# A change to a kernel

A Trainium2 kernel in Tile. Each change is traced through the code before it is run; then its result is given, and at the end why.

## The inputs

From the reference program:

~~~python
D_MODEL = 1024
BATCH = 1
SEQ = 512
DEPTH = 1
CHUNK = 64
MAX_STREAM_CHUNKS = 64
POOL_WINDOWS = (2, 4, 8, 16)
POOL_GROUPS = len(POOL_WINDOWS)
D_POOL = D_MODEL // 2
POOL_GW = D_POOL // POOL_GROUPS
D_CONV = D_MODEL // 2
CONV_WIDTH = 31
N_HEADS = 8
QK_NOPE = 64
QK_ROPE = 32
V_HEAD = 64
Q_LORA = 384
KV_LORA = 256
ROPE_THETA = 10000.0
Q_BLOCK = 128
N_BRANCH = 3
OFF_CONV = D_POOL
OFF_Q = OFF_CONV + 2 * D_CONV
OFF_KV = OFF_Q + Q_LORA
OFF_KR = OFF_KV + KV_LORA
OFF_GATE = OFF_KR + QK_ROPE
D_IN = OFF_GATE + N_BRANCH * D_MODEL
IN_SPLITS = (OFF_CONV, OFF_Q, OFF_KV, OFF_KR, OFF_GATE)
N_EXPERTS = 16
N_GROUPS = 4
EXPERTS_PER_GROUP = N_EXPERTS // N_GROUPS
TOPK_GROUPS = 1
TOP_K = 2
D_EXPERT = 512
MOE_BLOCK = 128
D_PLE = 256
DEEPNORM_ALPHA = (2 * DEPTH) ** 0.25
DEEPNORM_BETA = (8 * DEPTH) ** -0.25
LN_EPS = 1e-5
RMS_EPS = 1e-6
kernel_name = 'hybrid_pool_conv_mla_moe_deepnorm'
~~~

The reference program's inputs, by name, type and shape:

~~~text
x: float32 [1, 512, 1024]
p: float32 [1, 1, 512, 256]
positions: int32 [1, 512]
ln_in_g: float32 [1024]
ln_in_b: float32 [1024]
w_in: float32 [1, 1024, 5280]
b_gate: float32 [1, 3, 1024]
pool_w: float32 [1, 4, 128, 128]
pool_scale: float32 [1, 512]
pool_proj: float32 [1, 512, 1024]
conv_dw: float32 [1, 31, 512]
conv_b: float32 [1, 512]
conv_ln_g: float32 [1, 512]
conv_ln_b: float32 [1, 512]
conv_proj: float32 [1, 512, 1024]
q_norm_g: float32 [1, 384]
w_uq: float32 [1, 384, 768]
kv_norm_g: float32 [1, 256]
w_ukv: float32 [1, 256, 1024]
mla_proj: float32 [1, 512, 1024]
w_out: float32 [1, 1024, 1024]
ln1_g: float32 [1, 1024]
ln1_b: float32 [1, 1024]
w_router: float32 [1024, 16]
router_bias: float32 [16]
exp_w_up: float32 [1, 16, 1024, 1024]
exp_w_down: float32 [1, 16, 512, 1024]
ple_proj: float32 [1, 256, 1024]
ple_gate: float32 [1, 1024, 1024]
ln2_g: float32 [1, 1024]
ln2_b: float32 [1, 1024]
~~~

## The kernel

This version passes the check below. Parts that the changes do not touch are left out, as marked.

~~~python
import itertools
import math
from collections import deque
from contextlib import ExitStack
import concourse.bass as bass
import concourse.tile as tile
from concourse import mybir
from concourse._compat import with_exitstack
from concourse.masks import make_identity
F32 = mybir.dt.float32
F32R = mybir.dt.float32r
BF = mybir.dt.bfloat16
I32 = mybir.dt.int32
AF = mybir.ActivationFunctionType
OP = mybir.AluOpType
AX = mybir.AxisListType
PSUM = bass.MemoryType.PSUM
DRAM = bass.MemoryType.DRAM
P = 128
T = 512
D = 1024
KD = D // P
NT = T // P
NH = 8
E = 16
F = 512
CW = 31
ALPHA = 2.0 ** 0.25
LN_EPS = 1e-5
RMS_EPS = 1e-6
OFF_CONV = 512
OFF_Q = 1536
OFF_GATE = 2208
D_IN = 5280
SCALE = 96 ** -0.5
NEG = -1e30
NU = 13
NV = 10
NR2 = 0
NR3 = 4
NP2 = 3
NP3 = 2
LA = 3
UA = 3
NR = 8
NS = 6
PLE_AT = (1, 3)
def sl(i, n=P):
    return slice(i * n, (i + 1) * n)
@with_exitstack
def trunk_kernel(ctx: ExitStack, tc: tile.TileContext, a, out, dbg=None):
    nc = tc.nc
    dbg = dbg or {}
    def pool(stack, name, side="left", **kw):
        return stack.enter_context(tc.tile_pool(name=name, bufs=1, side=side, reuse_waits="tile", **kw))
    const = pool(ctx, "const")
    small = pool(ctx, "small")
    ring = pool(ctx, "ring")
    psum = pool(ctx, "psum", space=PSUM)
    dram = pool(ctx, "dram", space=DRAM)
    mix, mrg, late, late2 = ExitStack(), ExitStack(), ExitStack(), ExitStack()
    pers = pool(ctx, "pers")
    gen = pool(mix, "gen")
    right = pool(mrg, "right", side="right")
    h_d = dram.tile([T, D], F32, name="h_d")
    h1_d = dram.tile([T, D], F32, name="h1_d")
    mg_d = dram.tile([D, T], F32, name="mg_d")
    th_d = dram.tile([D, T], F32, name="th_d")
    acc_d = dram.tile([T + P, D], F32, name="acc_d")
    def unit(name, shape, dt=F32R):
        return gen.tile([P] + list(shape), dt, name=name, tag="u", bufs=NU)
    def punit(name, shape, dt=F32R):
        return pers.tile([P] + list(shape), dt, name=name, tag="v", bufs=NV)
    def runit(name, shape, dt=F32R):
        return right.tile([P] + list(shape), dt, name=name, tag="r", bufs=NR)
    def wide(name, n=T, dt=F32):
        return gen.tile([P, n], dt, name=name, tag="s", bufs=NS)
    def keep2k(name, n=T, dt=F32):
        return gen.tile([P, n], dt, name=name, tag="zc", bufs=6)
    def tiny(name, n, bufs=3, dt=F32):
        return small.tile([P, n], dt, name=name, bufs=bufs)
    def acc(name):
        return psum.tile([P, 512], F32, name=name, tag="acc", bufs=4)
    def trp(name, dt=F32):
        return psum.tile([P, 512], dt, name=name, tag="tr", bufs=2)
    def rows(v, i0, n):
        return bass.AP(tensor=v.tensor, offset=v.offset + i0 * P, ap=[[P, n], [1, P]])
    def bcast(v, off, n):
        return bass.AP(tensor=v.tensor, offset=v.offset + off, ap=[[0, P], [1, n]])
    def tok(v, tt, n, w):
        return bass.AP(tensor=v.tensor, offset=v.offset + tt * P * w, ap=[[w, P], [1, n]])
    def wsrc(v, off, ld, nk, ncol):
        return bass.AP(tensor=v.tensor, offset=v.offset + off, ap=[[ld, P], [P * ld, nk], [1, ncol]])
    def split(raw, hi, lo, scale=None):
        if scale is None:
            nc.scalar.activation(hi, raw, AF.Copy)
            nc.vector.tensor_tensor(out=lo, in0=raw, in1=hi.bitcast(F32), op=OP.subtract)
        else:
            nc.scalar.activation(hi, raw, AF.Copy, scale=scale)
            nc.vector.scalar_tensor_tensor(out=lo, in0=raw, scalar=scale, in1=hi.bitcast(F32),
                                           op0=OP.mult, op1=OP.subtract)
    def mm3(o, lhs, rhs, first, last):
        nc.tensor.matmul(o, lhs[0], rhs[0], start=first, stop=False)
        nc.tensor.matmul(o, lhs[0], rhs[1], start=False, stop=False)
        nc.tensor.matmul(o, lhs[1], rhs[0], start=False, stop=last)
    ALL = slice(None)
    def pair(hl, *idx):
        return hl[0][idx], hl[1][idx]
    chunks = []
    ready = {}
    def want(key, name, off, ld, nk, ncol, alloc=None, gains=None):
        chunks.append((key, name, off, ld, nk, ncol, alloc, gains))
    raws = []
    emitted = [0]
    def raw_tile(key, shape):
        return gen.tile([P] + shape, F32, name="raw", tag="raw", bufs=3)
    def next_hl(nk, ncol):
        return [ring.tile([P, nk, ncol], F32R, name=n, tag=n, bufs=3) for n in ("whi", "wlo")]
    def emit_raw():
        key, name, off, ld, nk, ncol = chunks[len(raws)][:6]
        raw = raw_tile(key, [nk, ncol])
        nc.sync.dma_start(raw, wsrc(a[name], off, ld, nk, ncol))
        raws.append(raw)
    def emit_chunk():
        i = emitted[0]
        emitted[0] += 1
        key, alloc, gains = chunks[i][0], chunks[i][6], chunks[i][7]
        while len(raws) <= i:
            emit_raw()
        raw = raws[i]
        nk, ncol = raw.shape[1:]
        hl = (alloc or next_hl)(nk, ncol)
        if gains is None:
            split(raw, hl[0], hl[1])
        else:
            for k in range(nk):
                split(raw[:, k, :], hl[0][:, k, :], hl[1][:, k, :], vcol(*gains[k]))
        ready[key] = hl
    def take(key, ahead=2):
        i = next(i for i, c in enumerate(chunks) if c[0] == key)
        while emitted[0] < min(i + 1 + ahead, half_chunks):
            emit_chunk()
        while len(raws) < min(i + 4, half_chunks):
            emit_raw()
        return ready.pop(key)
    def junk(n):
        return gen.tile([P, D], BF, name="jk", tag="fa", bufs=1)[:, :n]
# ... lines 148 to 161 left out
    def layer_norm(x, g, b, parts=1):
        nm, rs = layer_stats(x, D)
        w = D // parts
        nc.vector.scalar_tensor_tensor(out=x[:, :w], in0=x[:, :w], scalar=nm, in1=g[:, :w], op0=OP.add, op1=OP.mult)
        for i in range(parts):
            c = sl(i, w)
            if i:
                nc.vector.scalar_tensor_tensor(out=x[:, c], in0=x[:, c], scalar=nm, in1=g[:, c],
                                               op0=OP.add, op1=OP.mult)
            nc.vector.scalar_tensor_tensor(out=x[:, c], in0=x[:, c], scalar=rs, in1=b[:, c],
                                           op0=OP.mult, op1=OP.add)
    def load_gb(g, b, alloc):
        r = []
        for n, v in (("lng", g), ("lnb", b)):
            t = alloc(n, [D], F32)
            nc.sync.dma_start(t, bcast(v, 0, D))
            r.append(t)
        return r
    def dump(name, tt, src):
        if name in dbg:
            nc.gpsimd.dma_start(dbg[name][sl(tt), :], src)
    xt = []
    def load_x(tt):
        x = punit("xt", [D], F32)
        nc.sync.dma_start(x, tok(a["x"], tt, D, D))
        xt.append(x)
    load_x(0)
    gb_in = load_gb(a["ln_in_g"], a["ln_in_b"], punit)
    for tt in range(1, NT):
        load_x(tt)
    ident = const.tile([P, P], F32, name="ident")
    make_identity(nc, ident)
    mhalf = const.tile([P, 8], F32, name="mhalf")
    nc.vector.memset(mhalf, -0.5)
    warm = small.tile([P, 1], F32, name="warm", bufs=1)
# ... lines 197 to 208 left out
    def want_qkv(hf):
        want(("uq", hf, 0), "w_uq", 384 * hf, 768, 2, 384, gains=[("q_norm_g", 0), ("q_norm_g", 1)])
        want(("uq", hf, 1), "w_uq", 384 * hf + 2 * P * 768, 768, 1, 384, gains=[("q_norm_g", 2)])
        want(("ukv", hf), "w_ukv", 512 * hf, D, 2, 512, gains=[("kv_norm_g", 0), ("kv_norm_g", 1)])
    def want_gates(br, proj):
        for m in range(KD):
            want(("gl", br, m), "w_in", OFF_GATE + br * D + P * m, D_IN, KD, P)
            if proj and m % 2 == 0:
                want(("pj", br, m // 2), proj, P * m, D, 4, 256)
# ... lines 218 to 226 left out
    for n in range(2):
        for q in range(4):
            want(("wo", n, q), "w_out", 2 * q * P * D + 512 * n, D, 2, 512)
    def want_ple(q):
        for j in range(2):
            want(("pg", q, j), "ple_gate", 256 * q + 4 * j * P * D, D, 4, 256)
        want(("pp", q), "ple_proj", 256 * q, D, 2, 256)
    def want_expert(part, e, n):
        nk = 4 if part == "xu" else 2
        for q in range(nk):
            want((part, e, n, q), {"xu": "exp_w_up", "xd": "exp_w_down"}[part],
                 e * 2 * nk * P * D + 2 * q * P * D + 512 * n, D, 2, 512)
    want_ple(0)
    want_ple(1)
    want_expert("xu", 0, 0)
    for e in range(E):
        want_expert("xu", e, 1)
        if e + 1 < E:
            want_expert("xu", e + 1, 0)
        for n in range(2):
            want_expert("xd", e, n)
        if e in PLE_AT:
            want_ple(2 + PLE_AT.index(e))
    def new_T(name, alloc):
        return [[alloc(f"{name}{s}{q}", [2, T]) for q in range(KD // 2)] for s in range(2)]
    def kT_of(hl, k, cols):
        return hl[0][k // 2][:, k % 2, cols], hl[1][k // 2][:, k % 2, cols]
    def transpose_split(src, tt, hl):
        for q in range(4):
            pp = trp("tp")
            for k in range(2):
                nc.tensor.transpose(pp[:, sl(k)], src[:, sl(2 * q + k)], ident)
            split(pp[:, :256].rearrange("p (k c) -> p k c", k=2), hl[0][q][:, :, sl(tt)], hl[1][q][:, :, sl(tt)])
    hT = new_T("hT", unit)
    for tt in range(NT):
# ... lines 262 to 264 left out
        transpose_split(xt[tt], tt, hT)
    def w_in_tile(o, w, cols=ALL):
        for k in range(KD):
            mm3(o[:, cols], pair(w, ALL, k, ALL), kT_of(hT, k, cols), k == 0, k == KD - 1)
# ... lines 269 to 271 left out
    first = {}
    for key in (("ca", 0), ("cg", 0), ("ca", 1)):
        first[key] = (acc("c0"), take(key))
# ... lines 275 to 277 left out
    vr = gen.tile([64, P], F32, name="vr", tag="s", bufs=NS)
# ... lines 279 to 286 left out
    dwr = gen.tile([32, 512], F32, name="dwr", tag="s", bufs=NS)
    nc.sync.dma_start(dwr[:CW, :], bass.AP(tensor=a["conv_dw"].tensor, offset=a["conv_dw"].offset,
                                              ap=[[512, CW], [1, 512]]))
    pos_i = gen.tile([P, NT], I32, name="pos_i", bufs=1)
    nc.sync.dma_start(pos_i, bass.AP(tensor=a["positions"].tensor, offset=a["positions"].offset,
                                       ap=[[1, P], [P, NT]]))
    vec = gen.tile([P, nvec], F32, name="vec", bufs=1)
# ... lines 294 to 296 left out
    vhalf = gen.tile([P, nvec], F32, name="vhalf", bufs=1)
    nc.vector.tensor_scalar(vhalf, vec, 0.5, None, op0=OP.mult)
    dw = gen.tile([P, 4, 32], F32, name="dw", bufs=1)
# ... lines 300 to 304 left out
    def vcol(name, i, half=False):
        c = vo[name] + i
        return (vhalf if half else vec)[:, c:c + 1]
    def conv_tile(key):
        if key in first:
            return first[key][0]
        ps = acc("c1")
        w_in_tile(ps, take(key))
        return ps
    for m in range(4):
        pa = conv_tile(("ca", m))
        pg = conv_tile(("cg", m))
        th = wide("th")
        nc.scalar.activation(th, pg, AF.Tanh, scale=0.5)
# ... lines 319 to 334 left out
    def tap(n):
        for _ in range(n):
            next(tap_it, None)
    def conv_norm():
        nrm = []
        for tt in range(NT):
# ... lines 341 to 362 left out
    def zero_acc(zr):
        nc.gpsimd.memset(zr, 0.0)
        for i in range(NT + 1):
            nc.gpsimd.dma_start(acc_d[sl(i), :].rearrange("p (n c) -> p n c", n=2),
                                zr[:, None, :].to_broadcast([P, 2, 512]))
    zero_acc(wide("zr"))
    posf = gen.tile([P, NT], F32, name="posf", bufs=1)
    nc.vector.tensor_copy(posf, pos_i)
    invf = gen.tile([P, 16], F32, name="invf", bufs=1)
    for j in range(16):
        nc.gpsimd.memset(invf[:, j:j + 1], float(10000.0 ** (-j / 16.0)))
    ang = gen.tile([P, NT, 16], F32, name="ang", bufs=1)
    for tt in range(NT):
        nc.vector.tensor_scalar(ang[:, tt, :], invf, posf[:, tt:tt + 1], None, op0=OP.mult)
    cs = gen.tile([P, 2, NT, 16], F32, name="cs", bufs=1)
# ... lines 378 to 381 left out
    for s, (turn, lag) in enumerate(((0.25, 0.5 * math.pi), (0.0, 0.0))):
        kk = gen.tile([P, NT, 16], F32, name="kk", bufs=2)
        nc.vector.tensor_scalar(kk, ang, 1.0 / (2.0 * math.pi), turn, op0=OP.mult, op1=OP.add)
        nc.vector.tensor_scalar(kk, kk, magic, magic, op0=OP.add, op1=OP.subtract)
        rr = gen.tile([P, NT, 16], F32, name="rr", bufs=2)
# ... lines 387 to 393 left out
    cos2 = gen.tile([P, NT, 2, 16], F32, name="cos2", bufs=1)
    sin2 = gen.tile([P, NT, 2, 16], F32, name="sin2", bufs=1)
# ... lines 396 to 399 left out
    def rope(o, x, tt, n):
        c = cos2[:, tt:tt + 1]
        s = sin2[:, tt:tt + 1]
        if n > 1:
            c = c.to_broadcast([P, n, 2, 16])
            s = s.to_broadcast([P, n, 2, 16])
        ta = gen.tile([P, n, 2, 16], F32, name="ropea", tag=f"ropea{n}", bufs=2)
        tb = gen.tile([P, n, 2, 16], F32, name="ropeb", tag=f"ropeb{n}", bufs=2)
        nc.vector.tensor_tensor(out=ta, in0=x, in1=c, op=OP.mult)
        nc.vector.tensor_tensor(out=tb, in0=x, in1=s, op=OP.mult)
        nc.vector.tensor_tensor(out=o[:, :, 0, :], in0=ta[:, :, 0, :], in1=tb[:, :, 1, :], op=OP.add)
        nc.vector.tensor_tensor(out=o[:, :, 1, :], in0=ta[:, :, 1, :], in1=tb[:, :, 0, :], op=OP.add)
    rcnt = gen.tile([P, 16], F32, name="rcnt", bufs=1)
# ... lines 413 to 418 left out
    krot = gen.tile([P, NT, 1, 2, 16], F32, name="krot", bufs=1)
# ... lines 420 to 440 left out
    def latents_T(tt, latq, latk):
        for k in range(5):
            pp = trp("tl")
            src = latq[:, sl(k)] if k < 3 else latk[:, sl(k - 3)]
            nc.tensor.transpose(pp[:, :P], src, ident)
            split(pp[:, :P], cT[k][:, 0, sl(tt)], cT[k][:, 1, sl(tt)])
    for tt in range(NT):
# ... lines 448 to 470 left out
    def pool_map(g):
        ps = acc("pg")
        mm3(ps, pair(pw, ALL, g, ALL), (mh[0][g // 2][:, g % 2, :], mh[1][g // 2][:, g % 2, :]), True, True)
        split(ps, pm[0][g // 2][:, g % 2, :], pm[1][g // 2][:, g % 2, :], vcol("pool_scale", g))
# ... lines 475 to 505 left out
        def heads_T(tt, qa, ka):
            for src, dst in ((qa, qT), (ka, kT)):
                for j in range(2):
                    pp = trp("tqk")
                    for h in range(2):
                        nc.tensor.transpose(pp[:96, sl(h)], src[:, 2 * j + h, :], ident)
                    split(pp[:96, :256].rearrange("p (h c) -> p h c", h=2), dst[j][0][:96, :, sl(tt)],
                          dst[j][1][:96, :, sl(tt)])
        for tt in range(NT):
# ... lines 515 to 518 left out
    def attend(t, h, qp):
# ... lines 520 to 524 left out
        if j == 0 and qp == 0:
            fas[h // 2] = gen.tile([P, T], F32, name="fa", tag="fa", bufs=1)
        fa = fas[h // 2]
        nk = 2 * qp + 2
        ph = [[gen.tile([P, 2, 256], F32R, name=f"pT{s}", tag="pt", bufs=5) for s in range(2)] for _ in range(qp + 1)]
        for s in range(2):
            nc.gpsimd.memset(ph[qp][s][:, 1, 0:P].bitcast(F32), 0.0)
        for qb in (2 * qp, 2 * qp + 1):
            n = P * (qb + 1)
            nn = max(n, 256)
            ps = psum.tile([P, 512], F32, name="sc", tag="sc", bufs=2)
# ... lines 536 to 555 left out
        po = psum.tile([P, 512], F32, name="po", tag="sc", bufs=2)
# ... lines 557 to 569 left out
    def gate(br, m):
        ps = acc("gl")
        w_in_tile(ps, take(("gl", br, m)))
        th = wide("th")
        nc.scalar.activation(th, ps, AF.Tanh, scale=0.5, bias=vcol("b_gate", br * KD + m, True))
        return th
    wp = {}
    def project(br, m, src, th, part):
        if m % 2 == 0:
            wp[br] = take(("pj", br, m // 2))
        py = acc("y")
        for k in range(4):
            mm3(py, pair(wp[br], ALL, k, sl(m % 2)), (src(0, k), src(1, k)), k == 0, k == 3)
        nc.vector.scalar_tensor_tensor(out=th, in0=th, scalar=1.0, in1=py, op0=OP.add, op1=OP.mult)
        if part:
            pt_ = wide("part")
            nc.gpsimd.dma_start(pt_, mg_d[sl(m), :])
            nc.vector.tensor_tensor(out=th, in0=th, in1=pt_, op=OP.add)
# ... lines 588 to 592 left out
        th = gate(0, m)
# ... lines 594 to 599 left out
        th = gate(1, m)
# ... lines 601 to 604 left out
        th = gate(2, m)
# ... lines 606 to 612 left out
        th = wide("thc")
# ... lines 614 to 616 left out
        nc.scalar.activation(hi, th, AF.Copy, scale=0.5)
# ... lines 618 to 621 left out
    manual.enter_context(tc.manual_schedule())
    resid = pool(ctx, "resid")
    moe = pool(ctx, "moe")
    lateA = pool(late, "lateA")
    res = pool(late2, "res")
    def lunit(name, shape, dt=F32R):
        return lateA.tile([P] + list(shape), dt, name=name, bufs=1)
    def wide(name, n=T, dt=F32):
        return moe.tile([P, n], dt, name=name, tag="s", bufs=3)
    def junk(n):
        return moe.tile([P, D], BF, name="jk", tag="s", bufs=3)[:, :n]
    def rt(n, *s, dt=F32):
        return moe.tile([P] + list(s), dt, name=n, bufs=1)
    raw_slots = deque([(pers, "v", NV)] * NV + [(moe, "mr2", NR2)] * NR2)
    hl_slots = deque([(ring, ("whi", "wlo"), 3)] * 3 + [(res, ("rhi", "rlo"), NP2)] * NP2)
    def raw_tile(key, shape):
        pl, tag, n = raw_slots[0]
        raw_slots.rotate(-1)
        return pl.tile([P] + shape, F32, name="raw", tag=tag, bufs=n)
    def next_hl(nk, ncol):
        pl, tags, n = hl_slots[0]
        hl_slots.rotate(-1)
        return [pl.tile([P, nk, ncol], F32R, name=t, tag=t, bufs=n) for t in tags]
    def prefetch():
        while len(raws) < min(emitted[0] + len(raw_slots), len(chunks)):
            emit_raw()
    def take(key, ahead=None):
        i = next(i for i, c in enumerate(chunks) if c[0] == key)
        while emitted[0] < min(i + 1 + (LA if ahead is None else ahead), len(chunks)):
            emit_chunk()
            prefetch()
        return ready.pop(key)
    def gather(si, xg):
        nc.gpsimd.indirect_dma_start(out=xg, out_offset=None, in_=h1_d[:, :],
                                     in_offset=bass.IndirectOffsetOnAxis(ap=si, axis=0),
                                     bounds_check=T - 1, oob_is_err=False)
        return xg
    def advance(n):
        for _ in range(n):
            emit_chunk()
            prefetch()
    first_raws = emitted[0] + 8
    while len(raws) < first_raws:
        emit_raw()
    h1 = []
    for tt in range(NT):
        h1.append(resid.tile([P, D], F32, name=f"h1{tt}", bufs=1))
        nc.gpsimd.dma_start(h1[tt], h_d[sl(tt), :])
    gb1 = load_gb(a["ln1_g"], a["ln1_b"], lambda n, s_, dt: res.tile([P] + s_, dt, name=n, bufs=1))
    rw = rt("rw", KD, E)
    nc.sync.dma_start(rw, wsrc(a["w_router"], 0, E, KD, E))
    pt = [wide(f"pt{j}").rearrange("p (t c) -> p t c", t=2) for j in range(2)]
    for j in range(2):
        nc.sync.dma_start(pt[j], bass.AP(tensor=a["p"].tensor, offset=a["p"].offset + j * 2 * P * 256,
                                         ap=[[256, P], [P * 256, 2], [1, 256]]))
    rbias = rt("rbias", E)
    nc.sync.dma_start(rbias, bcast(a["router_bias"], 0, E))
    prefetch()
    h1T = [lunit(f"h1T{s_}", [KD, T]) for s_ in range(2)]
    pT = [lunit(f"pT{s_}", [2, T]) for s_ in range(2)]
# ... lines 682 to 696 left out
    def w_out_tiles(n, q, tt, w):
        for k in range(2):
            mm3(ps[n, tt], kT_of(mT, 2 * q + k, sl(tt)), pair(w, ALL, k, ALL), q == 0 and k == 0, q == 3 and k == 1)
    s1 = rt("s1h", NT, 2)
    def w_out_done(n, tt):
        hr = h1[tt][:, sl(n, 512)]
        nc.vector.scalar_tensor_tensor(out=hr, in0=hr, scalar=ALPHA, in1=ps[n, tt], op0=OP.mult, op1=OP.add,
                                       accum_out=s1[:, tt, n:n + 1])
    for tt in range(NT):
        ps[0, tt] = acc("wo")
    for q in range(4):
        w = take(("wo", 0, q))
        for tt in range(NT):
            w_out_tiles(0, q, tt, w)
        if q == 1:
            rwh, rwl = rt("rwh", KD, E, dt=F32R), rt("rwl", KD, E, dt=F32R)
            split(rw, rwh, rwl)
            for k in range(2):
# ... lines 715 to 717 left out
                nc.scalar.activation(pT[0][:, k, :], pp, AF.Copy, scale=0.5)
                nc.vector.scalar_tensor_tensor(out=pT[1][:, k, :], in0=pp, scalar=0.5, in1=pT[0][:, k, :].bitcast(F32),
                                               op0=OP.mult, op1=OP.subtract)
    for tt in range(NT):
        w_out_done(0, tt)
    w2 = [take(("wo", 1, q), 3 - q) for q in range(4)]
    advance(2)
    plg = acc("lg")[:, :NT * E]
    aff = rt("aff", NT, E)
    stats = {}
    def norm_sums(tt):
        w_out_done(1, tt)
        nm = tiny("nm", 1)
        nc.vector.tensor_scalar(nm, s1[:, tt, 0:1], s1[:, tt, 1:2], -1.0 / D, op0=OP.add, op1=OP.mult)
        s2 = tiny("s2", 1)
        nc.scalar.activation(junk(D), h1[tt], AF.Square, bias=nm, accum_out=s2)
        return nm, s2
    def norm_scale(tt, nm, s2):
        nc.vector.scalar_tensor_tensor(out=h1[tt], in0=h1[tt], scalar=nm, in1=gb1[0], op0=OP.add, op1=OP.mult)
        ve = tiny("ve", 1)
        nc.vector.tensor_scalar(ve, s2, 1.0 / D, LN_EPS, op0=OP.mult, op1=OP.add)
        rs = tiny("rs", 1)
        nc.gpsimd.tensor_tensor(out=rs, in0=ve, in1=mhalf[:, :1], op=OP.pow)
        nc.vector.scalar_tensor_tensor(out=h1[tt], in0=h1[tt], scalar=rs, in1=gb1[1], op0=OP.mult, op1=OP.add)
        nc.gpsimd.dma_start(h1_d[sl(tt), :], h1[tt])
        dump("h1", tt, h1[tt])
    def h1_T(tt):
        for q in range(2):
            pp = trp("tp")
            for k in range(4):
                nc.tensor.transpose(pp[:, sl(k)], h1[tt][:, sl(4 * q + k)], ident)
            split(pp.rearrange("p (k c) -> p k c", k=4), h1T[0][:, sl(q, 4), sl(tt)], h1T[1][:, sl(q, 4), sl(tt)])
    def logits(tt):
        for k in range(KD):
            mm3(plg[:, sl(tt, E)], (h1T[0][:, k, sl(tt)], h1T[1][:, k, sl(tt)]), (rwh[:, k, :], rwl[:, k, :]),
                k == 0, k == KD - 1)
    pw_ = {}
    def ple_weights(q):
        for j in range(2):
            pw_[q, j] = take(("pg", q, j), 0)
        pw_[q, 2] = take(("pp", q), 0)
    def ple_mm(q, tt):
        pg = acc("plg")[:, :256]
        for k in range(KD):
            mm3(pg, (h1T[0][:, k, sl(tt)], h1T[1][:, k, sl(tt)]), pair(pw_[q, k // 4], ALL, k % 4, ALL),
                k == 0, k == KD - 1)
        pe = acc("pe")[:, :256]
        for k in range(2):
            mm3(pe, (pT[0][:, k, sl(tt)], pT[1][:, k, sl(tt)]), pair(pw_[q, 2], ALL, k, ALL), k == 0, k == 1)
        th = moe.tile([P, 256], F32, name="eth", bufs=3)
        nc.scalar.activation(th, pg, AF.Tanh, scale=0.5)
        return q, tt, th, pe
    def ple_add(q, tt, th, pe):
        nc.vector.scalar_tensor_tensor(out=th, in0=th, scalar=1.0, in1=pe, op0=OP.add, op1=OP.mult)
        hr = h1[tt][:, sl(q, 256)]
        nc.vector.scalar_tensor_tensor(out=hr, in0=hr, scalar=ALPHA, in1=th, op0=OP.mult, op1=OP.add)
    def w_out_row(tt, qs):
        for q in qs:
            if q == 0:
                ps[1, tt] = psum.tile([P, 512], F32, name="wo", tag="sc", bufs=2)
            w_out_tiles(1, q, tt, w2[q])
# ... lines 779 to 782 left out
    w_out_row(2, range(1))
    h1_T(0)
    norm_scale(1, *n1)
    w_out_row(2, range(1, 4))
    n1 = norm_sums(2)
    logits(0)
    w_out_row(3, range(1))
    h1_T(1)
    norm_scale(2, *n1)
    w_out_row(3, range(1, 4))
    advance(1)
    norm_scale(3, *norm_sums(3))
    mrg.close()
    logits(1)
    ple_weights(0)
    e0 = ple_mm(0, 0)
    h1_T(2)
    ple_add(*e0)
    e0 = ple_mm(0, 1)
    h1_T(3)
    logits(2)
    ple_add(*e0)
    e0 = ple_mm(0, 2)
    ple_weights(1)
    logits(3)
    nc.scalar.activation(aff.rearrange("p t e -> p (t e)"), plg, AF.Tanh, scale=0.5)
    ple_add(*e0)
    e3 = ple_mm(0, 3)
    f0 = ple_mm(1, 0)
    nc.vector.tensor_scalar(aff, aff, 1.0, 0.5, op0=OP.add, op1=OP.mult)
    sel = rt("sel", NT, E)
    nc.vector.tensor_tensor(out=sel, in0=aff, in1=rbias[:, None, :].to_broadcast([P, NT, E]), op=OP.add)
    s4 = sel.rearrange("p t (g e) -> p (t g) e", e=4)
    pr6 = rt("pr6", NT * 4, 6)
# ... lines 817 to 821 left out
    def first_max(v, n, name, o=None):
        mx = rt(name + "m", NT)
        nc.vector.tensor_reduce(out=mx, in_=v, axis=AX.X, op=OP.max)
        if o is None:
            o = rt(name, NT, n)
        nc.vector.tensor_tensor(out=o, in0=v, in1=mx[:, :, None].to_broadcast([P, NT, n]), op=OP.is_equal)
        nc.vector.tensor_tensor(out=o, in0=o, in1=desc[:, None, :n].to_broadcast([P, NT, n]), op=OP.mult)
        nc.vector.tensor_reduce(out=mx, in_=o, axis=AX.X, op=OP.max)
        nc.vector.tensor_tensor(out=o, in0=desc[:, None, :n].to_broadcast([P, NT, n]),
                                in1=mx[:, :, None].to_broadcast([P, NT, n]), op=OP.is_equal)
        return o
    kept = first_max(gs, 4, "keep")
    selm = rt("selm", NT, E)
    sm4 = selm.rearrange("p t (g e) -> p (t g) e", e=4)
    def per_expert(v):
        return v.rearrange("p t g -> p (t g)")[:, :, None].to_broadcast([P, NT * 4, 4])
    nc.vector.tensor_tensor(out=sm4, in0=s4, in1=per_expert(kept), op=OP.mult)
    off = rt("off", NT, 4)
    nc.vector.tensor_scalar(off, kept, 1.0, 1e30, op0=OP.subtract, op1=OP.mult)
    nc.vector.tensor_tensor(out=sm4, in0=sm4, in1=per_expert(off), op=OP.add)
    rv = [rt(f"rv{c}", NT, 3, E) for c in range(2)]
    oh = [rv[c][:, :, 2, :] for c in range(2)]
# ... lines 844 to 846 left out
    first_max(selm2, E, "oh1", oh[1])
# ... lines 848 to 850 left out
    for tt in range(NT):
        o = pps[:, sl(tt, E)]
        for t2 in range(tt + 1):
            nc.tensor.matmul(o, tri if t2 == tt else ones, ohb[:, t2, :], start=t2 == 0, stop=t2 == tt)
    f1 = ple_mm(1, 1)
    wts = rt("wts", NT, 2)
    tmpa = rt("tmpa", NT, E)
    for c in range(2):
        nc.vector.tensor_tensor(out=tmpa, in0=aff, in1=oh[c], op=OP.mult)
        nc.vector.tensor_reduce(out=wts[:, :, c], in_=tmpa, axis=AX.X, op=OP.add)
    wsum = rt("wsum", NT)
# ... lines 862 to 881 left out
    ple_add(*e3)
    ple_add(*f0)
    f2 = ple_mm(1, 2)
    pslot = trp("slot")
    for c in range(2):
        for tt in range(NT):
            nc.tensor.matmul(pslot[:, :48], avs[c][:, tt, :], rv[c][:, tt].rearrange("p a e -> p (a e)"),
                             start=(c == 0 and tt == 0), stop=(c == 1 and tt == NT - 1))
    gidx = rt("gidx", E, dt=I32)
    nc.vector.tensor_scalar(gidx, pslot[:, :E], float(T), None, op0=OP.add)
    sv = rt("sv", 3, E)
    nc.vector.tensor_copy(sv.rearrange("p a e -> p (a e)"), pslot[:, :48])
    sif = rt("sif", E)
    nc.vector.tensor_scalar(sif, sv[:, 2, :], -1.0, 1.0, op0=OP.mult, op1=OP.add)
    nc.vector.scalar_tensor_tensor(out=sif, in0=sif, scalar=trash, in1=sv[:, 0, :], op0=OP.mult, op1=OP.add)
    sidx = rt("sidx", E, dt=I32)
    nc.vector.tensor_scalar(sidx, sif, float(T), None, op0=OP.add)
    xg = moe.tile([P, D], F32, name="xg", bufs=1)
    nc.gpsimd.memset(xg, 0.0)
    gather(gidx[:, 0:1], xg)
    ple_add(*f1)
    f3 = ple_mm(1, 3)
    pcn = trp("cnt")
    for tt in range(NT):
# ... lines 906 to 914 left out
    ple_add(*f2)
    ple_add(*f3)
    def flip(xg):
        xe = [moer.tile([P, KD, P], F32R, name=f"xe{s}", bufs=2) for s in range(2)]
        for q in range(2):
            pp = trp("tx")
            for k in range(4):
                nc.tensor.transpose(pp[:, sl(k)], xg[:, sl(4 * q + k)], ident)
            split(pp.rearrange("p (k c) -> p k c", k=4), xe[0][:, sl(q, 4), :], xe[1][:, sl(q, 4), :])
        return xe
    def up_proj(xe, w_up, up, count):
        for _ in range(count):
            k, n, w = next(w_up)
            mm3(up[n], pair(xe, ALL, k, ALL), w, k == 0, k == KD - 1)
    def glu(up):
        s = wide("s")
        nc.scalar.activation(s, up[0], AF.Silu)
        nc.vector.tensor_tensor(out=s, in0=s, in1=up[1], op=OP.mult)
        return s
    def act_T(s):
        pp = trp("ta")
        for k in range(4):
            nc.tensor.transpose(pp[:, sl(k)], s[:, sl(k)], ident)
        ae = [moer.tile([P, 4, P], F32R, name=f"ae{s_}", bufs=1) for s_ in range(2)]
        split(pp.rearrange("p (k c) -> p k c", k=4), ae[0], ae[1])
        return ae
    def down_proj(ae, w_dn):
        dn = [psum.tile([P, 512], F32, name="dn", tag="sc", bufs=2) for _ in range(2)]
        for k, n, w in w_dn:
            mm3(dn[n], pair(ae, ALL, k, ALL), w, k == 0, k == 3)
        return dn
    def scatter(dn, wt, si):
        yb = moer.tile([P, D], F32, name="yb", bufs=1)
        for n in range(2):
            nc.scalar.activation(yb[:, sl(n, 512)], dn[n], AF.Copy, scale=wt)
        nc.gpsimd.indirect_dma_start(out=acc_d[:, :], out_offset=bass.IndirectOffsetOnAxis(ap=si, axis=0),
                                     in_=yb, in_offset=None, compute_op=OP.add)
    def stream(key, n, first, last, ahead=None):
        for q in range(first, last):
            w = take(key + (n, q), ahead)
            for k in range(2):
                yield 2 * q + k, n, pair(w, ALL, k, ALL)
    def row_stream(v, base, nk):
        for k in range(nk):
            raw = raw_tile(None, [2, 512])
            ix = small.tile([P, 1], I32, name="ix", bufs=4)
            nc.vector.tensor_scalar(ix, base, float(k * P), None, op0=OP.add)
            nc.gpsimd.indirect_dma_start(out=raw.rearrange("p n c -> p (n c)"), out_offset=None,
                                         in_=v.rearrange("l e k n -> (l e k) n"),
                                         in_offset=bass.IndirectOffsetOnAxis(ap=ix, axis=0))
            hl = next_hl(2, 512)
            split(raw, hl[0], hl[1])
            for n in range(2):
                yield k, n, pair(hl, ALL, n, ALL)
    def extra_block(i, cum, cume, eid, lane):
        def st(n, *s, dt=F32):
            return moe.tile([P] + list(s), dt, name=n, tag="x" + n, bufs=1)
# ... lines 972 to 1010 left out
        xg = raw_tile(None, [D])
# ... lines 1012 to 1031 left out
    def final_loads():
        for tt in range(NT):
            nc.gpsimd.dma_start(h1[tt], acc_d[sl(tt), :], accum_op=OP.add)
    late2.close()
    for i in range(NP2):
        hl_slots.remove((res, ("rhi", "rlo"), NP2))
    moer = pool(ctx, "moer", side="right")
    hl_slots.extendleft([(moer, ("xhi", "xlo"), NP3)] * NP3)
    raw_slots.extendleft([(moer, "mr3", NR3)] * NR3)
    def up_part(e, n, first, last):
        if (n, first) == (0, 0):
            ups[e] = [acc("up") for _ in range(2)]
        up_proj(xes[e], stream(("xu", e), n, first, last), ups[e], 2 * (last - first))
    ups, xes = {}, {}
    xes[0] = flip(xg)
    gather(gidx[:, 1:2], xg)
    up_part(0, 0, 0, 4)
    for e in range(E):
        more = e + 1 < E
        if more:
            xes[e + 1] = flip(xg)
        if e + 2 < E:
            gather(gidx[:, e + 2:e + 3], xg)
        up_part(e, 1, 0, 4)
        s = glu(ups[e])
        if more:
            up_part(e + 1, 0, 0, UA)
        ae = act_T(s)
        if more:
            up_part(e + 1, 0, UA, 4)
        dn = down_proj(ae, itertools.chain(stream(("xd", e), 0, 0, 2), stream(("xd", e), 1, 0, 2)))
        if more:
            scatter(dn, sv[:, 1, e:e + 1], sidx[:, e:e + 1])
        if e in PLE_AT:
            q = 2 + PLE_AT.index(e)
            ple_weights(q)
            for tt in range(NT):
                ple_add(*ple_mm(q, tt))
        if e == PLE_AT[1]:
            late.close()
            lateB = pool(ctx, "lateB")
            toks = wide("toks")
            nc.gpsimd.iota(toks, pattern=[[1, T]], base=-T, channel_multiplier=0,
                           allow_small_or_imprecise_dtypes=True)
            last_hit = lateB.tile([P, T], F32R, name="last_hit", bufs=1)
            nc.vector.tensor_scalar(last_hit, toks, sv[:, 0, E - 1:E], None, op0=OP.is_equal)
            gb2 = load_gb(a["ln2_g"], a["ln2_b"], lambda n, s_, dt: lateB.tile([P] + s_, dt, name=n, bufs=1))
    manual.close()
    wl = sv[:, 1, E - 1:E]
    final_loads()
    yl = [lateB.tile([P, 2, 512], F32R, name=f"yl{s_}", bufs=1) for s_ in range(2)]
# ... lines 1083 to 1087 left out
    def final_psum(tt, n):
        if tt < 2:
            return acc("fin")
        if tt == 2:
            return trp("fin")
        return psum.tile([P, 512], F32, name="fin", tag="sc", bufs=2)
# ... lines 1094 to 1113 left out
    def final_scale(tt):
        po, nm, s2 = fst[tt]
        r = h1[tt]
        for n in range(2):
            nc.vector.scalar_tensor_tensor(out=r[:, sl(n, 512)], in0=po[n], scalar=nm, in1=gb2[0][:, sl(n, 512)],
                                           op0=OP.add, op1=OP.mult)
        ve = tiny("ve", 1)
        nc.vector.tensor_scalar(ve, s2[:, 0:1], s2[:, 1:2], 1.0 / D, op0=OP.add, op1=OP.mult)
        nc.vector.tensor_scalar(ve, ve, LN_EPS, None, op0=OP.add)
        rs = tiny("rs", 1)
        nc.gpsimd.tensor_tensor(out=rs, in0=ve, in1=mhalf[:, :1], op=OP.pow)
        return rs
    def final_store(tt, rs):
        for n in range(2):
            hr = h1[tt][:, sl(n, 512)]
            nc.vector.scalar_tensor_tensor(out=hr, in0=hr, scalar=rs, in1=gb2[1][:, sl(n, 512)],
                                           op0=OP.mult, op1=OP.add)
            nc.sync.dma_start(out[sl(tt), sl(n, 512)], hr)
    fst = [final_sum(0), final_sum(1)]
    frs = [final_scale(0)]
    for tt in range(1, NT):
# ... lines 1135 to 1139 left out
_INS = ['x', 'p', 'positions', 'ln_in_g', 'ln_in_b', 'w_in', 'b_gate', 'pool_w', 'pool_scale', 'pool_proj',
# ... lines 1141 to 1143 left out
def kernel(**inputs):
# ... lines 1145 to 1149 left out
    for name in _INS:
        v = np.ascontiguousarray(inputs[name])
        arrays[f"in_{name}_dram"] = v
        aps[name] = nc.dram_tensor(f"in_{name}_dram", v.shape, mybir.dt.from_np(v.dtype), kind="ExternalInput").ap()
    out = nc.dram_tensor("out_0_dram", (1, T, D), F32, kind="ExternalOutput").ap()
# ... lines 1155 to 1159 left out
~~~

## The check

Each version is built for the chip and then run in the instruction-level simulator with its race detector on. The run must end, and the outputs must be finite and agree with the reference within bounds. A version can fail by a data race, a semaphore race, a deadlock, NaN or inf, wrong values, a read of memory that it has not written, or a refusal by the build. The simulator fills memory that was never written with NaN and refuses most reads of bytes that still belong to an earlier tile. Tile gives a tile its slot at its first write; tiles of one tag take their slots in the order in which the code first writes them, while other ready work may be reordered; a deadlock over slots is found when the kernel is built. The race detector takes semaphore waits and drains, with what follows from them, as order. Queue order serves between TensorE's matmuls and transposes, except in the row-tile case below; on another engine it does not order a compute instruction's write after an earlier compute instruction's read, whatever the distance. It also counts as data races, when nothing orders them, two engines on one PSUM bank and 32-partition quadrant, reads included; two matmuls from different row tiles of one tiling mode into one bank and quadrant; and two Pool instructions in which different Q7 cores both read or both write the same 16 partitions, the cores being counted from each operand's start partition. A wait on an engine's compute instruction covers its earlier compute instructions. Most reads of SBUF or PSUM bytes last written under another tensor's name are refused, padding included.

## Change 1, to the kernel above

~~~diff
--- before.py
+++ after.py
@@ -32,18 +32,18 @@
 OFF_Q = 1536
 OFF_GATE = 2208
 D_IN = 5280
+PLO = (0, 240, 502, 764, 1024)
 SCALE = 96 ** -0.5
 NEG = -1e30
 NU = 13
 NV = 10
-NR2 = 0
-NR3 = 4
-NP2 = 3
-NP3 = 2
-LA = 3
-UA = 3
 NR = 8
 NS = 6
+NR2 = 4
+NR3 = 3
+NP2 = 2
+LA = 3
+GB_AT = 11
 PLE_AT = (1, 3)
 def sl(i, n=P):
     return slice(i * n, (i + 1) * n)
@@ -118,8 +118,13 @@
         return [ring.tile([P, nk, ncol], F32R, name=n, tag=n, bufs=3) for n in ("whi", "wlo")]
     def emit_raw():
         key, name, off, ld, nk, ncol = chunks[len(raws)][:6]
-        raw = raw_tile(key, [nk, ncol])
-        nc.sync.dma_start(raw, wsrc(a[name], off, ld, nk, ncol))
+        if key[:2] == ("pg", 0):
+            raw = raw_tile(key, [nk, E + ncol])
+            nc.sync.dma_start(raw[:, :, :E], wsrc(a["w_router"], key[2] * 4 * P * E, E, nk, E))
+            nc.sync.dma_start(raw[:, :, E:], wsrc(a[name], off, ld, nk, ncol))
+        else:
+            raw = raw_tile(key, [nk, ncol])
+            nc.sync.dma_start(raw, wsrc(a[name], off, ld, nk, ncol))
         raws.append(raw)
     def emit_chunk():
         i = emitted[0]
@@ -228,25 +233,33 @@
         for q in range(4):
             want(("wo", n, q), "w_out", 2 * q * P * D + 512 * n, D, 2, 512)
     def want_ple(q):
+        n = PLO[q + 1] - PLO[q]
         for j in range(2):
-            want(("pg", q, j), "ple_gate", 256 * q + 4 * j * P * D, D, 4, 256)
-        want(("pp", q), "ple_proj", 256 * q, D, 2, 256)
+            want(("pg", q, j), "ple_gate", PLO[q] + 4 * j * P * D, D, 4, n)
+        want(("pp", q), "ple_proj", PLO[q], D, 2, n)
     def want_expert(part, e, n):
         nk = 4 if part == "xu" else 2
         for q in range(nk):
             want((part, e, n, q), {"xu": "exp_w_up", "xd": "exp_w_down"}[part],
                  e * 2 * nk * P * D + 2 * q * P * D + 512 * n, D, 2, 512)
+    def want_down(e):
+        for n in range(2):
+            want_expert("xd", e, n)
     want_ple(0)
     want_ple(1)
-    want_expert("xu", 0, 0)
+    for n in range(2):
+        want_expert("xu", 0, n)
     for e in range(E):
-        want_expert("xu", e, 1)
+        if 0 < e < E - 1:
+            want_down(e - 1)
+        if e in PLE_AT:
+            want_ple(2 + PLE_AT.index(e))
         if e + 1 < E:
             want_expert("xu", e + 1, 0)
-        for n in range(2):
-            want_expert("xd", e, n)
-        if e in PLE_AT:
-            want_ple(2 + PLE_AT.index(e))
+            if e + 2 == E:
+                want_down(e)
+            want_expert("xu", e + 1, 1)
+    want_down(E - 1)
     def new_T(name, alloc):
         return [[alloc(f"{name}{s}{q}", [2, T]) for q in range(KD // 2)] for s in range(2)]
     def kT_of(hl, k, cols):
@@ -623,7 +636,6 @@
     resid = pool(ctx, "resid")
     moe = pool(ctx, "moe")
     lateA = pool(late, "lateA")
-    res = pool(late2, "res")
     def lunit(name, shape, dt=F32R):
         return lateA.tile([P] + list(shape), dt, name=name, bufs=1)
     def wide(name, n=T, dt=F32):
@@ -632,44 +644,45 @@
         return moe.tile([P, D], BF, name="jk", tag="s", bufs=3)[:, :n]
     def rt(n, *s, dt=F32):
         return moe.tile([P] + list(s), dt, name=n, bufs=1)
-    raw_slots = deque([(pers, "v", NV)] * NV + [(moe, "mr2", NR2)] * NR2)
-    hl_slots = deque([(ring, ("whi", "wlo"), 3)] * 3 + [(res, ("rhi", "rlo"), NP2)] * NP2)
-    def raw_tile(key, shape):
-        pl, tag, n = raw_slots[0]
+    raw_slots = deque([[pers, "v", NV, -1] for _ in range(NV)] + [[moe, "mr2", NR2, -1] for _ in range(NR2)])
+    hl_slots = deque([(ring, ("whi", "wlo"), 3)] * 3 + [(moe, ("xhi", "xlo"), NP2)] * NP2)
+    held = {"gb": 1}
+    def raw_free():
+        i = raw_slots[0][3]
+        return not held[i] if i in held else i < emitted[0]
+    def raw_tile(owner, shape):
+        slot = raw_slots[0]
         raw_slots.rotate(-1)
-        return pl.tile([P] + shape, F32, name="raw", tag=tag, bufs=n)
+        slot[3] = len(raws) if owner is None or owner not in held else owner
+        return slot[0].tile([P] + shape, F32, name="raw", tag=slot[1], bufs=slot[2])
     def next_hl(nk, ncol):
         pl, tags, n = hl_slots[0]
         hl_slots.rotate(-1)
         return [pl.tile([P, nk, ncol], F32R, name=t, tag=t, bufs=n) for t in tags]
     def prefetch():
-        while len(raws) < min(emitted[0] + len(raw_slots), len(chunks)):
+        while raw_free() and len(raws) < len(chunks):
             emit_raw()
-    def take(key, ahead=None):
+    def take(key, ahead=0):
         i = next(i for i, c in enumerate(chunks) if c[0] == key)
-        while emitted[0] < min(i + 1 + (LA if ahead is None else ahead), len(chunks)):
+        advance(min(i + 1 + ahead, len(chunks)) - emitted[0])
+        return ready.pop(key)
+    def advance(n):
+        for _ in range(n):
             emit_chunk()
             prefetch()
-        return ready.pop(key)
     def gather(si, xg):
         nc.gpsimd.indirect_dma_start(out=xg, out_offset=None, in_=h1_d[:, :],
                                      in_offset=bass.IndirectOffsetOnAxis(ap=si, axis=0),
                                      bounds_check=T - 1, oob_is_err=False)
         return xg
-    def advance(n):
-        for _ in range(n):
-            emit_chunk()
-            prefetch()
-    first_raws = emitted[0] + 8
-    while len(raws) < first_raws:
+    first = emitted[0]
+    while len(raws) < first + GB_AT:
         emit_raw()
     h1 = []
     for tt in range(NT):
         h1.append(resid.tile([P, D], F32, name=f"h1{tt}", bufs=1))
         nc.gpsimd.dma_start(h1[tt], h_d[sl(tt), :])
-    gb1 = load_gb(a["ln1_g"], a["ln1_b"], lambda n, s_, dt: res.tile([P] + s_, dt, name=n, bufs=1))
-    rw = rt("rw", KD, E)
-    nc.sync.dma_start(rw, wsrc(a["w_router"], 0, E, KD, E))
+    gb1 = load_gb(a["ln1_g"], a["ln1_b"], lambda n, s_, dt: raw_tile("gb", s_))
     pt = [wide(f"pt{j}").rearrange("p (t c) -> p t c", t=2) for j in range(2)]
     for j in range(2):
         nc.sync.dma_start(pt[j], bass.AP(tensor=a["p"].tensor, offset=a["p"].offset + j * 2 * P * 256,
@@ -705,12 +718,10 @@
     for tt in range(NT):
         ps[0, tt] = acc("wo")
     for q in range(4):
-        w = take(("wo", 0, q))
+        w = take(("wo", 0, q), LA)
         for tt in range(NT):
             w_out_tiles(0, q, tt, w)
         if q == 1:
-            rwh, rwl = rt("rwh", KD, E, dt=F32R), rt("rwl", KD, E, dt=F32R)
-            split(rw, rwh, rwl)
             for k in range(2):
                 pp = trp("pp")
                 for tt in range(NT):
@@ -720,11 +731,8 @@
                                                op0=OP.mult, op1=OP.subtract)
     for tt in range(NT):
         w_out_done(0, tt)
-    w2 = [take(("wo", 1, q), 3 - q) for q in range(4)]
-    advance(2)
-    plg = acc("lg")[:, :NT * E]
+    w2 = [take(("wo", 1, q), 4 - q) for q in range(4)]
     aff = rt("aff", NT, E)
-    stats = {}
     def norm_sums(tt):
         w_out_done(1, tt)
         nm = tiny("nm", 1)
@@ -747,29 +755,35 @@
             for k in range(4):
                 nc.tensor.transpose(pp[:, sl(k)], h1[tt][:, sl(4 * q + k)], ident)
             split(pp.rearrange("p (k c) -> p k c", k=4), h1T[0][:, sl(q, 4), sl(tt)], h1T[1][:, sl(q, 4), sl(tt)])
-    def logits(tt):
-        for k in range(KD):
-            mm3(plg[:, sl(tt, E)], (h1T[0][:, k, sl(tt)], h1T[1][:, k, sl(tt)]), (rwh[:, k, :], rwl[:, k, :]),
+    pw_ = {}
+    pgs = {}
+    def ple_gate(q, tt, k0=0, k1=KD):
+        n = PLO[q + 1] - PLO[q] + (E if q == 0 else 0)
+        if k0 == 0:
+            pgs[q, tt] = acc("plg")[:, :n]
+        for k in range(k0, k1):
+            if ("pg", q, k // 4) not in pw_:
+                pw_["pg", q, k // 4] = take(("pg", q, k // 4))
+            mm3(pgs[q, tt], (h1T[0][:, k, sl(tt)], h1T[1][:, k, sl(tt)]), pair(pw_["pg", q, k // 4], ALL, k % 4, ALL),
                 k == 0, k == KD - 1)
-    pw_ = {}
-    def ple_weights(q):
-        for j in range(2):
-            pw_[q, j] = take(("pg", q, j), 0)
-        pw_[q, 2] = take(("pp", q), 0)
-    def ple_mm(q, tt):
-        pg = acc("plg")[:, :256]
-        for k in range(KD):
-            mm3(pg, (h1T[0][:, k, sl(tt)], h1T[1][:, k, sl(tt)]), pair(pw_[q, k // 4], ALL, k % 4, ALL),
-                k == 0, k == KD - 1)
-        pe = acc("pe")[:, :256]
+    def ple_mm(q, tt, k0=0):
+        ple_gate(q, tt, k0)
+        n = PLO[q + 1] - PLO[q]
+        pg = pgs[q, tt]
+        if q == 0:
+            nc.scalar.activation(aff[:, tt, :], pg[:, :E], AF.Tanh, scale=0.5)
+            pg = pg[:, E:]
+        th = moe.tile([P, n], F32, name="eth", bufs=3)
+        nc.scalar.activation(th, pg, AF.Tanh, scale=0.5)
+        if ("pp", q) not in pw_:
+            pw_["pp", q] = take(("pp", q))
+        pe = psum.tile([P, 512], F32, name="pe", tag="sc", bufs=2)[:, :n]
         for k in range(2):
-            mm3(pe, (pT[0][:, k, sl(tt)], pT[1][:, k, sl(tt)]), pair(pw_[q, 2], ALL, k, ALL), k == 0, k == 1)
-        th = moe.tile([P, 256], F32, name="eth", bufs=3)
-        nc.scalar.activation(th, pg, AF.Tanh, scale=0.5)
+            mm3(pe, (pT[0][:, k, sl(tt)], pT[1][:, k, sl(tt)]), pair(pw_["pp", q], ALL, k, ALL), k == 0, k == 1)
         return q, tt, th, pe
     def ple_add(q, tt, th, pe):
         nc.vector.scalar_tensor_tensor(out=th, in0=th, scalar=1.0, in1=pe, op0=OP.add, op1=OP.mult)
-        hr = h1[tt][:, sl(q, 256)]
+        hr = h1[tt][:, PLO[q]:PLO[q + 1]]
         nc.vector.scalar_tensor_tensor(out=hr, in0=hr, scalar=ALPHA, in1=th, op0=OP.mult, op1=OP.add)
     def w_out_row(tt, qs):
         for q in qs:
@@ -785,30 +799,28 @@
     norm_scale(1, *n1)
     w_out_row(2, range(1, 4))
     n1 = norm_sums(2)
-    logits(0)
     w_out_row(3, range(1))
     h1_T(1)
     norm_scale(2, *n1)
     w_out_row(3, range(1, 4))
-    advance(1)
+    advance(2)
     norm_scale(3, *norm_sums(3))
+    held["gb"] = 0
     mrg.close()
-    logits(1)
-    ple_weights(0)
+    moer = pool(ctx, "moer", side="right")
+    raw_slots.extendleft([[moer, "mr3", NR3, -1] for _ in range(NR3)])
+    prefetch()
     e0 = ple_mm(0, 0)
     h1_T(2)
+    ple_gate(0, 1, 0, 4)
+    h1_T(3)
+    e1 = ple_mm(0, 1, 4)
     ple_add(*e0)
-    e0 = ple_mm(0, 1)
-    h1_T(3)
-    logits(2)
-    ple_add(*e0)
-    e0 = ple_mm(0, 2)
-    ple_weights(1)
-    logits(3)
-    nc.scalar.activation(aff.rearrange("p t e -> p (t e)"), plg, AF.Tanh, scale=0.5)
-    ple_add(*e0)
+    advance(2)
+    e2 = ple_mm(0, 2)
+    ple_add(*e1)
     e3 = ple_mm(0, 3)
-    f0 = ple_mm(1, 0)
+    ple_add(*e2)
     nc.vector.tensor_scalar(aff, aff, 1.0, 0.5, op0=OP.add, op1=OP.mult)
     sel = rt("sel", NT, E)
     nc.vector.tensor_tensor(out=sel, in0=aff, in1=rbias[:, None, :].to_broadcast([P, NT, E]), op=OP.add)
@@ -831,6 +843,8 @@
                                 in1=mx[:, :, None].to_broadcast([P, NT, n]), op=OP.is_equal)
         return o
     kept = first_max(gs, 4, "keep")
+    ple_add(*e3)
+    advance(1)
     selm = rt("selm", NT, E)
     sm4 = selm.rearrange("p t (g e) -> p (t g) e", e=4)
     def per_expert(v):
@@ -840,6 +854,7 @@
     nc.vector.tensor_scalar(off, kept, 1.0, 1e30, op0=OP.subtract, op1=OP.mult)
     nc.vector.tensor_tensor(out=sm4, in0=sm4, in1=per_expert(off), op=OP.add)
     rv = [rt(f"rv{c}", NT, 3, E) for c in range(2)]
+    f0 = ple_mm(1, 0)
     oh = [rv[c][:, :, 2, :] for c in range(2)]
     first_max(selm, E, "oh0", oh[0])
     selm2 = rt("selm2", NT, E)
@@ -853,6 +868,7 @@
         for t2 in range(tt + 1):
             nc.tensor.matmul(o, tri if t2 == tt else ones, ohb[:, t2, :], start=t2 == 0, stop=t2 == tt)
     f1 = ple_mm(1, 1)
+    ple_add(*f0)
     wts = rt("wts", NT, 2)
     tmpa = rt("tmpa", NT, E)
     for c in range(2):
@@ -879,9 +895,8 @@
         nc.vector.tensor_tensor(out=av, in0=slotf[:, None, :].to_broadcast([P, NT, P]),
                                 in1=pk_[:, :, c:c + 1].to_broadcast([P, NT, P]), op=OP.is_equal)
         avs.append(av)
-    ple_add(*e3)
-    ple_add(*f0)
-    f2 = ple_mm(1, 2)
+    ple_add(*f1)
+    ple_gate(1, 2, 0, 4)
     pslot = trp("slot")
     for c in range(2):
         for tt in range(NT):
@@ -889,6 +904,11 @@
                              start=(c == 0 and tt == 0), stop=(c == 1 and tt == NT - 1))
     gidx = rt("gidx", E, dt=I32)
     nc.vector.tensor_scalar(gidx, pslot[:, :E], float(T), None, op0=OP.add)
+    xg = moer.tile([P, D], F32, name="xg", bufs=1)
+    nc.gpsimd.memset(xg, 0.0)
+    gather(gidx[:, 0:1], xg)
+    f2 = ple_mm(1, 2, 4)
+    advance(2)
     sv = rt("sv", 3, E)
     nc.vector.tensor_copy(sv.rearrange("p a e -> p (a e)"), pslot[:, :48])
     sif = rt("sif", E)
@@ -896,10 +916,7 @@
     nc.vector.scalar_tensor_tensor(out=sif, in0=sif, scalar=trash, in1=sv[:, 0, :], op0=OP.mult, op1=OP.add)
     sidx = rt("sidx", E, dt=I32)
     nc.vector.tensor_scalar(sidx, sif, float(T), None, op0=OP.add)
-    xg = moe.tile([P, D], F32, name="xg", bufs=1)
-    nc.gpsimd.memset(xg, 0.0)
-    gather(gidx[:, 0:1], xg)
-    ple_add(*f1)
+    ple_add(*f2)
     f3 = ple_mm(1, 3)
     pcn = trp("cnt")
     for tt in range(NT):
@@ -912,10 +929,9 @@
     nc.vector.tensor_reduce(out=nov, in_=over, axis=AX.X, op=OP.add)
     novi = rt("novi", 1, dt=I32)
     nc.vector.tensor_copy(novi, nov)
-    ple_add(*f2)
     ple_add(*f3)
     def flip(xg):
-        xe = [moer.tile([P, KD, P], F32R, name=f"xe{s}", bufs=2) for s in range(2)]
+        xe = [moer.tile([P, KD, P], F32R, name=f"xe{s}", bufs=1) for s in range(2)]
         for q in range(2):
             pp = trp("tx")
             for k in range(4):
@@ -1032,41 +1048,37 @@
     def final_loads():
         for tt in range(NT):
             nc.gpsimd.dma_start(h1[tt], acc_d[sl(tt), :], accum_op=OP.add)
-    late2.close()
-    for i in range(NP2):
-        hl_slots.remove((res, ("rhi", "rlo"), NP2))
-    moer = pool(ctx, "moer", side="right")
-    hl_slots.extendleft([(moer, ("xhi", "xlo"), NP3)] * NP3)
-    raw_slots.extendleft([(moer, "mr3", NR3)] * NR3)
-    def up_part(e, n, first, last):
-        if (n, first) == (0, 0):
+    def up_part(e, n):
+        if n == 0:
             ups[e] = [acc("up") for _ in range(2)]
-        up_proj(xes[e], stream(("xu", e), n, first, last), ups[e], 2 * (last - first))
-    ups, xes = {}, {}
-    xes[0] = flip(xg)
+        up_proj(xe, stream(("xu", e), n, 0, 4, LA), ups[e], KD)
+    def down(ae, e):
+        dn = down_proj(ae, itertools.chain(*[stream(("xd", e), n, 0, 2, LA) for n in range(2)]))
+        if e + 1 < E:
+            scatter(dn, sv[:, 1, e:e + 1], sidx[:, e:e + 1])
+        return dn
+    ups = {}
+    xe = flip(xg)
     gather(gidx[:, 1:2], xg)
-    up_part(0, 0, 0, 4)
+    up_part(0, 0)
+    up_part(0, 1)
     for e in range(E):
-        more = e + 1 < E
-        if more:
-            xes[e + 1] = flip(xg)
+        s = glu(ups[e])
+        if e + 1 < E:
+            xe = flip(xg)
         if e + 2 < E:
             gather(gidx[:, e + 2:e + 3], xg)
-        up_part(e, 1, 0, 4)
-        s = glu(ups[e])
-        if more:
-            up_part(e + 1, 0, 0, UA)
+        if 0 < e < E - 1:
+            down(ae, e - 1)
+        if e in PLE_AT:
+            for tt in range(NT):
+                ple_add(*ple_mm(2 + PLE_AT.index(e), tt))
         ae = act_T(s)
-        if more:
-            up_part(e + 1, 0, UA, 4)
-        dn = down_proj(ae, itertools.chain(stream(("xd", e), 0, 0, 2), stream(("xd", e), 1, 0, 2)))
-        if more:
-            scatter(dn, sv[:, 1, e:e + 1], sidx[:, e:e + 1])
-        if e in PLE_AT:
-            q = 2 + PLE_AT.index(e)
-            ple_weights(q)
-            for tt in range(NT):
-                ple_add(*ple_mm(q, tt))
+        if e + 1 < E:
+            up_part(e + 1, 0)
+            if e + 2 == E:
+                down(ae, e)
+            up_part(e + 1, 1)
         if e == PLE_AT[1]:
             late.close()
             lateB = pool(ctx, "lateB")
@@ -1076,6 +1088,7 @@
             last_hit = lateB.tile([P, T], F32R, name="last_hit", bufs=1)
             nc.vector.tensor_scalar(last_hit, toks, sv[:, 0, E - 1:E], None, op0=OP.is_equal)
             gb2 = load_gb(a["ln2_g"], a["ln2_b"], lambda n, s_, dt: lateB.tile([P] + s_, dt, name=n, bufs=1))
+    dn = down(ae, E - 1)
     manual.close()
     wl = sv[:, 1, E - 1:E]
     final_loads()
~~~

### Trace

1. The diff, hunk by hunk.
 - Constants: `PLO`, `GB_AT`, and new `NR2/NR3/NP2`; `NP3` and `UA` go.
 - `emit_raw`: for keys `("pg", 0, j)` the router columns are loaded beside the gate columns, in one raw tile.
 - Wants: PLE widths from `PLO`; the down chunks run one expert later.
 - Slots: `res` goes; `mr2` and `xhi/xlo` live in `moe`; raw slots carry an owner; `gb1` takes two raw slots, guarded by `held`.
 - `w2` looks ahead `4 - q`; `rw`, `plg`, `logits`, `stats` go.
 - `ple_gate/ple_mm`: `pg` in tag `acc`, `pe` in tag `sc`, `aff` per token tile.
 - `moer` opens after `mrg.close()`; `xg` moves there; `xe` gets one buffer.
 - The expert loop: `down(ae, e-1)` comes after `glu(e)`.

2. Router columns. `raw_tile(key, [nk, E + ncol])` is [4, 16+240] = 4x256. The source offset `key[2] * 4 * P * E` starts at row 512j with row length 16, which matches k = 4j..4j+3. The two DMAs write columns 0–15 and 16–255, so all 256 are written before `split(raw, ...)`. `nk, ncol = raw.shape[1:]` gives hl tiles [4,256]. `ple_gate` uses n = 240+16 = 256 for q = 0, so output and moving widths agree. Logits land in `pg[:, :E]`, gates in `pg[:, E:]`. The old affinity was tanh of half the logits, then add 1, times 0.5; the new per-tile `activation` keeps that, and the vector step on `aff` follows `ple_mm(0, 3)`, the last writer.

3. PLE widths are 240, 262, 262, 260. They sum to 1024, and `ple_add` slices `h1[tt][:, PLO[q]:PLO[q + 1]]`. All widths are even and below 512 fp32, so each output stays in one bank.

4. Do chunk order and use order agree? Wants: pg00, pg01, pp0, pg10, pg11, pp1, xu(0,0), xu(0,1), xu(1,0), xu(1,1), then for e=1: xd(0), ple 2, xu(2,0), xu(2,1). Use at e=0: `up_part(1, 0)`, `up_part(1, 1)`; at e=1: `down(ae, 0)`, ple 2, xu(2). A middle trip, e=3: xd(2), ple 3, xu(4), the same both ways. At e=14: xd(13), xu(15,0), xd(14), xu(15,1), and after the loop xd(15). The loop does `down(ae, 13)`, `up_part(15, 0)`, `down(ae, 14)`, `up_part(15, 1)`; e=15 skips `down`, and `dn = down(ae, E - 1)` closes. They agree.

5. Can a split be issued before the last reader of its hl slot? There are five slots, so chunk i needs chunk i-5 finished in code order. With wo(0,0) as chunk 0: `take(("wo",0,q), LA)` reaches q+3, at most 6 (slot of 1, done). `w2` with `4 - q` reaches chunk 8, pg00, in the slot of chunk 3, read before. `advance(2)` after row 3 emits 9 and 10 into the slots of 4 and 5 (wo 1,0 and 1,1), whose last reads are in the row 3 calls above. The next `advance(2)` emits 11, 12 into those of 6, 7. `advance(1)` emits 13 over pg00, after `ple_mm(0, 3)`. `advance(2)` after f2 emits 14, 15 over pg01 and pp0, also finished. Streams take i and emit to i+3, into the slot of i-2; the generator only reaches that take after the matmuls of i-1. At ple 2 the three chunks were already emitted by the last down takes. No cycle.

6. Raw slots: 10 `v` plus 4 `mr2`. Raws 0–9 take v, 10 takes m0, `gb1` takes m1 and m2, 11 takes m3. Emitting chunk i frees `v_i`: raws 12–21 follow. After chunk 10, raw 22 takes m0 and the head is m1, owner "gb"; `not held["gb"]` is False, so it stops. `held["gb"] = 0` follows `norm_scale(3, ...)`, the last reader of `gb1`. Three `mr3` slots then go to the front: raws 23–25, then m1 and m2 give 26 and 27, and m3 with owner 11 is not below 11 emitted. Seventeen raws over seventeen slots. Rotation keeps the order within each tag. The DMAs into `moer` wait for reads of the closed right pool, all issued above.

7. PSUM. `pe` in `sc` has two buffers: e2 needs `ple_add(*e0)`, e3 needs `ple_add(*e1)`, f0 needs e2's, f1 needs e3's, f2 needs f0's, f3 needs f1's; every one is issued earlier. `acc` has four banks; `pgs` entries are read by ScalarE in their own `ple_mm`, and the split groups (0,1) and (1,2) keep a bank each, with `start` only at k=0. The Trainium skill's PSUM page says a `first_mm` clears bits over the bank, which concerns only groups sharing one; the split groups do not. Threads `th` number at most three outstanding on three buffers.

8. One buffer of `xe`: `flip(xg)` at e follows `up_part(e, 1)`, the last read of the old `xe`. One buffer of `ae`: `down(ae, e-1)` precedes `act_T(s)`; at e=14 `down(ae, 14)` precedes e=15's. `xg` is gathered for e+2 after the flip of e+1, and is memset after `moer` opens. `late.close()` at e=3 follows ple 3, the last reader of `h1T` and `pT`.

9. Names. `first = emitted[0]` rebinds the dictionary that `conv_tile` reads, but its printed calls are over by then. Whether left-out lines still read `stats`, `rw` or `late2` cannot be seen; `late2` still exists, and the printed users of the removed names are all changed.

10. Space in the late phase, in bytes: `res` gave 24576+8192 = 32768, and the right pool 32768. Now `mr2` adds 4x4192 = 16768, `xhi/xlo` 4x4192 = 16768; `moe` loses `xg` 4096 and `rw, rwh, rwl` 1536, and `eth` gains 96. `moer` is 12288+4096+8192+4096+4096 = 32768. New: 33536-5632+96+32768 = 60768 against 65536, plus 960 for `v` and 576 for the ring. It is smaller than the old peak.

11. Those 1536 bytes (4192 in place of 4096 in 16 slots) also exist while `gen` and `right` are open. The printed large tags there sum to about 202 KB of roughly 213 KB (in thousands), and the left-out tiles of qkv, heads and pool_group prevent a total. This stays open as a build risk.

12. Extra blocks: `raw_tile(None, ...)` gives owner `len(raws)`, and `prefetch` is guarded by `len(raws) < len(chunks)`. Lines of extra_block and overflow are left out.

13. Weighing: no order, slot or bank fault was found. The riskiest new access is the reuse of `gb1`'s slots by raws 26 and 27, closed by `held["gb"] = 0` placed after `norm_scale(3, ...)`. The remaining risk is the space in the first phase. The forecast is a pass.

Verdict before the run: it passes the check (chance of passing: 75 in 100).

### Result

The version passed the check.

## Why change 1 passed

A near version read memory that it had not written, or went out of bounds:

~~~text
RuntimeError: Attempt to read data for sbuf tensor aff_4565 (id: 786) accessed memory that's potentially conflicting with
  - z0_254 (line 79, id: 51)
  - cv1_1155 (line 79, id: 187)
~~~

From that version to this one:

~~~diff
--- before.py
+++ after.py
@@ -818,6 +818,8 @@
     ple_add(*e0)
     advance(2)
+    e2 = ple_mm(0, 2)
     ple_add(*e1)
     e3 = ple_mm(0, 3)
+    ple_add(*e2)
     nc.vector.tensor_scalar(aff, aff, 1.0, 0.5, op0=OP.add, op1=OP.mult)
     sel = rt("sel", NT, E)
@@ -843,5 +845,4 @@
     kept = first_max(gs, 4, "keep")
     ple_add(*e3)
-    e2 = ple_mm(0, 2)
     advance(1)
     selm = rt("selm", NT, E)
@@ -859,5 +860,4 @@
     selm2 = rt("selm2", NT, E)
     nc.vector.scalar_tensor_tensor(out=selm2, in0=oh[0], scalar=-2e30, in1=selm, op0=OP.mult, op1=OP.add)
-    ple_add(*e2)
     first_max(selm2, E, "oh1", oh[1])
     ohb = rt("ohb", NT, E, dt=BF)
~~~

`aff` used to be filled by one activation over all four token tiles; now each `ple_mm(0, tt)` writes only its own part, `nc.scalar.activation(aff[:, tt, :], pg[:, :E], AF.Tanh, scale=0.5)`. The first reader takes the whole tile: `nc.vector.tensor_scalar(aff, aff, 1.0, 0.5, ...)`. All four calls must therefore stand before it in the code. Tile makes a read wait for writes already issued, not for one issued later.

`e2 = ple_mm(0, 2)` between `ple_add(*e0)` and `ple_add(*e1)` keeps this right, beside the calls for tiles 0, 1 and 3. In the near version that call came after `first_max(gs, 4, "keep")`, so `aff[:, 2, :]` had no writer before the vector step. Its message refuses a read of `aff_4565` over bytes that had belonged to `z0_254` and `cv1_1155`. The reading instruction is not named; likely it is that `tensor_scalar`.

The rule, that most reads of bytes last written under another tensor's name are refused, comes from the stated check and the message. On a chip (not run) the near code's router would likely take stale bytes for token tile 2, and the late activation would then put unscaled tanh into `aff`.

The trace in hindsight. Step 2 decides the `aff` risk, but thinly: it cites that the vector step follows `ple_mm(0, 3)`, "the last writer". The near version also had `ple_mm(0, 3)` before that step and failed, so the point that matters is that tiles 0, 1 and 2 precede it as well. Step 13 ranked the `gb1` slots as riskiest and did not return to `aff`.

The pass settles the space doubt of step 11 and the build-time side of the slot counts in steps 5 and 6, and shows that no left-out line broke on the removed names of step 9. Steps 9, 11 and 12 leaned on left-out lines and said so.

To carry over. When one write of a whole tile is split into per-part writes inside a helper, check that every part's call, not just the highest-numbered one, stands in the code before the first read of the whole tile.
